# A change to a kernel

A Trainium2 kernel in Tile for eight cores. Each change is traced through the code before it is run; then its result is given, and at the end why.

## The inputs

From the reference program:

~~~python
D_MODEL = 1024
BATCH = 1
SEQ = 512
DEPTH = 2
CTX_LEN = 256
GRID_W = 64
MIX_WIDTH = D_MODEL
GLA_HEADS = 4
GLA_DV = MIX_WIDTH // 2 // GLA_HEADS
GLA_DK = GLA_DV // 2
GLA_RANK = 16
GLA_TAU = 16.0
GLA_CHUNK = 64
GLA_K_W = GLA_HEADS * GLA_DK
GLA_V_W = GLA_HEADS * GLA_DV
FOURIER_GROUPS = 4
FOURIER_WIDTH = MIX_WIDTH // 4
CONV_GROUPS = 4
CONV_WIDTH = MIX_WIDTH - GLA_V_W - FOURIER_WIDTH
CONV_K = 3
FFN_HIDDEN = -(-8 * D_MODEL // (3 * 256)) * 256
RMS_EPS = 1e-6
N_MOD = 6
STATE_COLS = GLA_K_W + GLA_V_W + 2 * GLA_RANK
IN_COLS = STATE_COLS + GLA_K_W + GLA_V_W + FOURIER_WIDTH + 3 * CONV_WIDTH
STATE_SPLITS = [GLA_K_W, GLA_K_W + GLA_V_W, GLA_K_W + GLA_V_W + GLA_RANK]
kernel_name = "hybrid_gla_fourier_conv_dit_block"
_drawn_inputs = setup_float32
def setup_float32(seed: int = 0) -> dict:
    key = jax.random.key(0)
    ks = jax.random.split(key, 24)
    f32 = jnp.float32
    D = D_MODEL
    def nrm(k, shape, scale):
        return jax.random.normal(k, shape, f32) * scale
    def gain(k, shape):
        return 1.0 + 0.05 * jax.random.normal(k, shape, f32)
    return {
        "x": nrm(ks[0], (BATCH, SEQ, D), 1.0),
        "c": nrm(ks[1], (BATCH, D), 1.0),
        "ctx": nrm(ks[2], (BATCH, CTX_LEN, D), 1.0),
        "c_ctx": nrm(ks[3], (D,), 1.0),
        "w_mod": nrm(ks[4], (DEPTH, D, N_MOD * D), 0.5 * D ** -0.5),
        "b_mod": nrm(ks[5], (DEPTH, N_MOD * D), 0.02),
        "g_mix_pre": gain(ks[6], (DEPTH, D)),
        "g_mix_post": gain(ks[7], (DEPTH, D)),
        "g_ffn_pre": gain(ks[8], (DEPTH, D)),
        "g_ffn_post": gain(ks[9], (DEPTH, D)),
        "w_in": nrm(ks[10], (DEPTH, D, IN_COLS), D ** -0.5),
        "w_dec_f": nrm(ks[11], (DEPTH, GLA_RANK, GLA_K_W), GLA_RANK ** -0.5),
        "b_dec_f": nrm(ks[12], (DEPTH, GLA_K_W), 0.1),
        "w_dec_b": nrm(ks[13], (DEPTH, GLA_RANK, GLA_K_W), GLA_RANK ** -0.5),
        "b_dec_b": nrm(ks[14], (DEPTH, GLA_K_W), 0.1),
        "gla_norm_w": gain(ks[15], (DEPTH, GLA_V_W)),
        "conv_w": nrm(ks[16], (DEPTH, CONV_K, CONV_WIDTH), CONV_K ** -0.5),
        "conv_b": nrm(ks[17], (DEPTH, CONV_WIDTH), 0.02),
        "w_out": nrm(ks[18], (DEPTH, MIX_WIDTH, D), MIX_WIDTH ** -0.5),
        "w_ffn_in": nrm(ks[19], (DEPTH, D, 2 * FFN_HIDDEN), D ** -0.5),
        "w_ffn_out": nrm(ks[20], (DEPTH, FFN_HIDDEN, D), FFN_HIDDEN ** -0.5),
    }
def setup_float32(seed=0):
    import zlib
    import numpy as np
    out = dict(_drawn_inputs(seed))
    spreads = {}
    factors = {'ctx': 2.79,
     'c_ctx': 4.06,
     'g_mix_post': 3.214,
     'g_ffn_post': 3.18,
     'b_dec_f': 4.914,
     'b_dec_b': 4.862,
     'gla_norm_w': 5.357,
     'conv_b': 8.0}
    for name, (base, spread) in spreads.items():
        noise = np.random.default_rng([zlib.crc32(name.encode()), seed]).standard_normal(out[name].shape)
        drawn = base * np.exp(spread * noise) if base else spread * noise
        out[name] = __import__('jax').numpy.asarray(drawn.astype(out[name].dtype))
    for name, factor in factors.items():
        out[name] = (out[name] * factor).astype(out[name].dtype)
    return out
def setup_inputs():
    return {k: jnp.asarray(v).astype(jnp.bfloat16) for k, v in setup_float32(0).items()}
~~~

## The kernel

This version passes the check below. Parts that the changes do not touch are left out, as marked.

~~~python
import math
import numpy as np
import ml_dtypes
import concourse.bass as bass
from concourse import mybir
from concourse.kernels.custom_comms.mesh import tile_mesh_einops_device
DT = mybir.dt
BF = DT.bfloat16
F32 = DT.float32
AF = mybir.ActivationFunctionType
OP = mybir.AluOpType
GROUPS = [list(range(8))]
ALL = ("core_a", "core_b", "hbm")
HEAD = ("core_a", "core_b")
EPS = 1e-6
KT = 8
NS = 22
# ... lines 18 to 28 left out
def _consts():
    p = np.arange(128)
    j, i = p[:, None], p[None, :]
    same = (j // 64) == (i // 64)
# ... lines 33 to 40 stand in the diff
    parts["cum_f"] = same * (jc <= ic) * s
    parts["cum_b"] = same * (jc >= ic) * s
    parts["rem_f"] = same * (jc > ic) * s
    parts["rem_b"] = same * (jc < ic) * s
    parts["msk_f"] = same * (jc <= ic) * 1.0
    parts["msk_b"] = same * (jc >= ic) * 1.0
# ... lines 47 to 51 left out
    for nm, fn in (("dftc", np.cos), ("dfts", lambda a: -np.sin(a))):
# ... lines 53 to 58 left out
        parts[nm] = m.reshape(128, 512)
# ... lines 60 to 71 left out
def _pos():
    n, dim, gw = 512, 1024, 64
    row = np.repeat(np.arange(n // gw), gw).astype(np.float32)
# ... lines 75 to 82 left out
def kernel(tc, ins, outs):
    nc = tc.nc
    out = outs[0]
    cst_np, coff = _consts()
    cst_d = nc.inline_tensor(cst_np, name="cst_tab")
    dft_d = nc.inline_tensor(_dft512(), name="dft_tab")
    pos_d = nc.inline_tensor(_pos(), name="pos_tab")
    V, S, T, G = nc.vector, nc.scalar, nc.tensor, nc.gpsimd
    def dma(o, i):
        nc.sync.dma_start(out=o, in_=i)
    with tc.sbuf_pool(name="sb", bufs=1) as sb, tc.sbuf_pool(name="wk", bufs=1) as wk, tc.psum_pool(
        name="ps", bufs=8
    ) as psp:
# ... lines 96 to 116 stand in the diff
        rows2 = sb.tile([112, 128], BF, name="rows2")
        nc.scalar.dma_start(out=rows2[96:104, :], in_=ins["c"][0, :].rearrange("(k p) -> k p", p=128))
        nc.scalar.dma_start(out=rows2[104:112, :], in_=ins["c_ctx"][:].rearrange("(k p) -> k p", p=128))
        nc.scalar.dma_start(out=rows2[0:96, :], in_=ins["b_mod"][:, :].rearrange("l (q p) -> (l q) p", p=128))
# ... lines 121 to 137 left out
        wA = [sb.tile([128, KT, 160], BF, name=f"wA{l}") for l in range(2)]
        wQ = [sb.tile([128, KT, 64], BF, name=f"wQ{l}") for l in range(2)]
        wC = [sb.tile([128, KT, 128], BF, name=f"wC{l}") for l in range(2)]
        wRt = sb.tile([128, KT, 512], BF, name="wR")
        wR = [wRt, wRt]
        wKQ = [sb.tile([128, 2, KT, 2, 64], BF, name=f"wKQ{l}") for l in range(2)]
        wOt = sb.tile([128, KT, 1024], BF, name="wO", tag="wO")
        wO = [wOt, wOt]
        wFt = sb.tile([128, KT, 704], BF, name="wF")
        wF = [wFt, wFt]
        w2t = sb.tile([128, NS, 1024], BF, name="w2")
# ... lines 149 to 203 stand in the diff
            for i, (b, n) in enumerate(FB):
                for h in range(2):
                    tdma(
                        wF[l][:, :, 352 * h + 128 * i : 352 * h + 128 * i + n],
                        w[l, :, bass.ds(2816 * h + b + pid * n, n)].rearrange("(k p) c -> p k c", p=128),
                    )
        def load_ffn2(l):
            w = ins["w_ffn_out"]
# ... lines 212 to 226 stand in the diff
        par2 = sb.tile([128, 112], F32, name="par2")
        V.tensor_copy(par2[:], rp2[:])
        e0 = sb.tile([128, 16], F32, name="e0")
        S.activation(e0[:], par2[:, 96:112], AF.Tanh, scale=0.5)
        V.tensor_scalar(e0[:], e0[:], 0.5, 0.5, OP.mult, OP.add)
        sc = sb.tile([128, 2, KT], BF, name="sc")
        V.tensor_mul(sc[:].rearrange("p a k -> p (a k)"), e0[:], par2[:, 96:112])
        par = sb.tile([128, 72], F32, name="par")
        def small_params():
# ... lines 236 to 241 stand in the diff
        xtp = ps([128, KT, 96], BF)
        for k in range(KT):
            T.transpose(xtp[:, k, :], xt[:, 128 * k : 128 * k + 128], ident[0:96, 0:96])
        for nm in ("c", "x"):
            st = streams[nm]
            tl = st["tl"]
            res = sb.tile([128, KT, tl], F32, name=f"res_{nm}")
            if nm == "x":
                V.tensor_add(res[:], xtp[:, :, 0:64], pos[:])
            else:
# ... lines 252 to 267 stand in the diff
            w, nq, r0 = ((wm1, 2, 0), (wm2, 4, 16))[part]
            mp = ps([128, nq, 2])
            for q in range(nq):
                for k in range(KT):
                    T.matmul(
                        mp[:, q, :],
                        w[l][:, k, 128 * q : 128 * q + 128],
                        sc[:, :, k],
                        start=(k == 0),
                        stop=(k == KT - 1),
                    )
            ml = sb.tile([128, nq * 2], F32, name=f"ml{l}{part}")
            V.tensor_copy(ml[:], mp[:].rearrange("p q c -> p (q c)"))
            mg = sb.tile([128, 8, nq * 2], F32, name=f"mg{l}{part}")
            tile_mesh_einops_device(
                tc, mg[:], ml[:], repeat="R p f -> S p R f", replica_groups=GROUPS, stream="m"
# ... lines 284 to 295 stand in the diff
            for si in range(2):
                if what == "pre":
                    A = sb.tile([128, KT], F32, name=f"cA{l}{si}{sub}")
                    gpre = par[:, 32 * sub + 8 * l : 32 * sub + 8 * l + 8]
                    V.scalar_tensor_tensor(A[:], m[:, b + 8 : b + 16, si], 1.0, gpre, OP.add, OP.mult)
                    coef[l][si, sub, "A"] = A[:]
                    coef[l][si, sub, "B"] = m[:, b : b + 8, si]
                else:
                    Gt = sb.tile([128, KT], F32, name=f"cG{l}{si}{sub}")
                    gpost = par[:, 16 + 32 * sub + 8 * l : 16 + 32 * sub + 8 * l + 8]
                    V.tensor_mul(Gt[:], m[:, b + 16 : b + 24, si], gpost)
                    coef[l][si, sub, "G"] = Gt[:]
        def bk(ap, tl):
# ... lines 309 to 367 stand in the diff
            def hk(k):
                return H[:, k, :, :]
            vt = wk.tile([128, nt, 64], BF, name=f"vt_{nm}")
# ... lines 371 to 410 stand in the diff
            for m in range(nt):
                for d, nmd in enumerate(("rem_f", "rem_b")):
# ... lines 413 to 465 stand in the diff
                        p_[:],
                        wKQ[l][:, wi, k, :, :].rearrange("p d c -> p (d c)"),
                        hk(k),
# ... lines 469 to 480 stand in the diff
                        T.matmul(
                            gm[64 * d : 64 * d + 64, 128 * m : 128 * m + 128],
                            lg[:, m, 64 * d : 64 * d + 64],
                            C(f"{nmm}_{dn}"),
                            start=True,
                            stop=True,
                        )
                for sc_ in scales:
# ... lines 489 to 497 stand in the diff
                for m in range(nt):
                    cs = slice(128 * m, 128 * m + 128)
                    T.matmul(
                        sp[:, m, :],
                        kn[64 * d : 64 * d + 64, cs],
                        qp[64 * d : 64 * d + 64, cs],
                        start=True,
                        stop=True,
                    )
# ... lines 507 to 515 stand in the diff
                T.matmul(op_[:, cs], vt[:, m, :], Ps[0][:, m, :], start=True, stop=False)
                T.matmul(op_[:, cs], vt[:, m, :], Ps[1][:, m, :], start=False, stop=False)
# ... lines 518 to 542 stand in the diff
            V.scalar_tensor_tensor(
# ... lines 544 to 561 stand in the diff
            h = st["h"]
            rp_ = ps([128, 4, tl])
            for a in range(4):
                for k in range(KT):
                    T.matmul(
                        rp_[:, a, :],
                        wR[l][:, k, a : 512 : 4],
                        h[:, k, :],
                        start=(k == 0),
                        stop=(k == KT - 1),
# ... lines 572 to 582 stand in the diff
            fp = ps([128, 2, tl])
            for j in range(2):
                n = 0
                for a, dn in enumerate(("dftc", "dfts")):
                    for b in range(2):
                        T.matmul(
# ... lines 589 to 595 left out
            yf = wk.tile([128, 2, tl], BF, name=f"yf_{nm}")
            V.tensor_copy(yf[:], fp[:])
# ... lines 598 to 620 stand in the diff
            for i, M in enumerate((128, 128, 96)):
# ... lines 622 to 634 stand in the diff
                hp = sb.tile([M, 8, tl], BF, name=f"hp{i}_{nm}")
                V.scalar_tensor_tensor(
                    hp[:].rearrange("p S t -> p (S t)"), pa[:], 0.5, e[:], OP.mult, OP.mult
# ... lines 638 to 678 stand in the diff
        load_r(1)
        y = mix_out(c, 0)
# ... lines 681 to 694 stand in the diff
        y = ffn_out(c, 0)
# ... lines 696 to 722 stand in the diff
~~~

## The check

Each version is built for the chip and then run in the instruction-level simulator with its race detector on. The run must end, and the outputs must be finite and agree with the reference within bounds. A version can fail by a data race, a semaphore race, a deadlock, NaN or inf, wrong values, a read of memory that it has not written, or a refusal by the build. The simulator fills memory that was never written with NaN and refuses most reads of bytes that still belong to an earlier tile. Tile gives a tile its slot at its first write; tiles of one tag take their slots in the order in which the code first writes them, while other ready work may be reordered; a deadlock over slots is found when the kernel is built.

## Change 1, to the kernel above

~~~diff
--- before.py
+++ after.py
@@ -33,8 +33,13 @@
     jc, ic = j % 64, i % 64
     parts = {}
     parts["ident"] = np.eye(128)
-    parts["ones"] = np.ones((128, 128))
-    parts["blk32"] = ((j // 32) == (i // 32)).astype(float)
+    parts["ones"] = np.full((128, 128), 1.0 / 1024)
+    parts["blk32"] = ((j // 32) == (i // 32)) / 128.0
+    e = np.zeros((128, 128))
+    e[0] = np.asarray(EPS, ml_dtypes.bfloat16).astype(float)
+    e[1] = EPS - e[0]
+    parts["eps"] = e
+    parts["one"] = np.ones((128, 64))
     s = -1.0 / 16.0
     parts["mid_f"] = same * ((jc <= ic) * 1.0 - (jc <= 31)) * s
     parts["mid_b"] = same * ((jc >= ic) * 1.0 - (jc >= 32)) * s
@@ -96,21 +101,45 @@
         def ps(shape, dtype=F32):
             return psp.tile(shape, dtype, name="pst", tag="ps")
         NCST = cst_np.shape[1]
+        NC0 = coff["mid_f"][0]
         cst = sb.tile([128, NCST], BF, name="cst")
-        dma(cst[:], cst_d[:, :])
+        dma(cst[:, 0:NC0], cst_d[:, 0:NC0])
         def C(nm):
             o, w = coff[nm]
             return cst[:, o : o + w]
         pid = nc.sync.partition_id()
         wm1 = [sb.tile([128, KT, 256], BF, name="wm1", tag="wm1"), None]
         wm2 = [sb.tile([128, KT, 512], BF, name="wm2", tag="wm2"), None]
+        hist, gates = [], []
+        def after(d, i, why):
+            tc.add_manual_dep(
+                d.ins,
+                i.ins.name,
+                mybir.DependencyInfo(mybir.DependencyClass.Sync, mybir.DependencyReason.DATA),
+                reason=why,
+            )
+        def gate(i):
+            gates.append(i)
+        def tdma(o, i, depth=3):
+            d = nc.sync.dma_start(out=o, in_=i)
+            if len(hist) >= depth:
+                after(d, hist[-depth], "bound the weight loads in flight")
+            while gates:
+                after(d, gates.pop(), "keep the weight loads behind the exchanges")
+            hist.append(d)
         def load_mod1(l):
-            dma(wm1[l][:], ins["w_mod"][l, :, bass.ds(pid * 256, 256)].rearrange("(k p) c -> p k c", p=128))
+            for h in range(2):
+                tdma(
+                    wm1[l][:, 4 * h : 4 * h + 4, :],
+                    ins["w_mod"][l, 512 * h : 512 * h + 512, bass.ds(pid * 256, 256)].rearrange(
+                        "(k p) c -> p k c", p=128
+                    ),
+                )
         def load_mod2(l):
-            for h in range(2):
-                dma(
-                    wm2[l][:, 4 * h : 4 * h + 4, :],
-                    ins["w_mod"][l, 512 * h : 512 * h + 512, bass.ds(2048 + pid * 512, 512)].rearrange(
+            for h in range(4):
+                tdma(
+                    wm2[l][:, 2 * h : 2 * h + 2, :],
+                    ins["w_mod"][l, 256 * h : 256 * h + 256, bass.ds(2048 + pid * 512, 512)].rearrange(
                         "(k p) c -> p k c", p=128
                     ),
                 )
@@ -149,55 +178,48 @@
         w2 = [w2t, w2t]
         wdec = [sb.tile([33, 128], BF, name=f"wdec{l}") for l in range(2)]
         dft = sb.tile([128, 2, 4, 512], BF, name="dft")
-        hist = []
-        def tdma(o, i, depth=4):
-            d = nc.sync.dma_start(out=o, in_=i)
-            if len(hist) >= depth:
-                tc.add_manual_dep(
-                    d.ins,
-                    hist[-depth].ins.name,
-                    mybir.DependencyInfo(mybir.DependencyClass.Sync, mybir.DependencyReason.DATA),
-                    reason="bound the weight loads in flight",
-                )
-            hist.append(d)
         def load_in(l):
             w = ins["w_in"]
             hd = pid // 2
             def src(o, n):
                 return w[l, :, bass.ds(o, n)].rearrange("(k p) c -> p k c", p=128)
             V.memset(wdec[l][0:32, :], 0.0)
-            dma(wC[l][:, :, 32:64], w[l, :, 768:800].rearrange("(k p) c -> p k c", p=128))
+            tdma(wC[l][:, :, 32:64], w[l, :, 768:800].rearrange("(k p) c -> p k c", p=128))
             G.dma_start(out=wdec[l][0:16, 0:64], in_=ins["w_dec_f"][l, :, :])
             G.dma_start(out=wdec[l][16:32, 64:128], in_=ins["w_dec_b"][l, :, :])
             G.dma_start(out=wdec[l][32:33, 0:64], in_=ins["b_dec_f"][l : l + 1, :])
             G.dma_start(out=wdec[l][32:33, 64:128], in_=ins["b_dec_b"][l : l + 1, :])
-            dma(wC[l][:, :, 0:32], src(1824 + pid * 32, 32))
-            dma(wC[l][:, :, 64:96], src(2080 + pid * 32, 32))
-            dma(wC[l][:, :, 96:128], src(2336 + pid * 32, 32))
-            dma(wA[l][:, :, 0:64], src(256 + pid * 64, 64))
-            dma(wA[l][:, :, 64:128], src(hd * 64, 64))
-            dma(wA[l][:, :, 128:160], src(1568 + pid * 32, 32))
-            dma(wQ[l][:, :, :], src(800 + hd * 64, 64))
+            tdma(wC[l][:, :, 0:32], src(1824 + pid * 32, 32))
+            tdma(wC[l][:, :, 64:96], src(2080 + pid * 32, 32))
+            tdma(wC[l][:, :, 96:128], src(2336 + pid * 32, 32))
+            tdma(wA[l][:, :, 0:64], src(256 + pid * 64, 64))
+            tdma(wA[l][:, :, 64:128], src(hd * 64, 64))
+            tdma(wA[l][:, :, 128:160], src(1568 + pid * 32, 32))
+            tdma(wQ[l][:, :, :], src(800 + hd * 64, 64))
+        def dup_kq(l):
             for d in range(2):
                 V.tensor_copy(wKQ[l][:, 0, :, d, :], wA[l][:, :, 64:128])
                 V.tensor_copy(wKQ[l][:, 1, :, d, :], wQ[l][:, :, :])
         def load_r(l):
-            for hh in range(2):
+            for hh in range(4):
                 tdma(
-                    wR[l][:, 4 * hh : 4 * hh + 4, :],
-                    ins["w_in"][l, 512 * hh : 512 * hh + 512, 1056:1568].rearrange("(k p) c -> p k c", p=128),
+                    wR[l][:, 2 * hh : 2 * hh + 2, :],
+                    ins["w_in"][l, 256 * hh : 256 * hh + 256, 1056:1568].rearrange("(k p) c -> p k c", p=128),
                 )
         def load_dft():
             dd = dft_d[:, :].rearrange("p (a k n) -> p a k n", a=2, k=4)
             for a in range(2):
-                tdma(dft[:, a, :, :], dd[:, a, :, :])
+                for h in range(2):
+                    tdma(dft[:, a, 2 * h : 2 * h + 2, :], dd[:, a, 2 * h : 2 * h + 2, :])
         def load_out(l):
             w = ins["w_out"]
-            tdma(wO[l][:, 6:8, :], w[l, 768:1024, :].rearrange("(q a) n -> q a n", a=2))
-            tdma(wO[l][:, 4:6, :], w[l, 512:768, :].rearrange("(j p) n -> p j n", p=128))
+            for h in range(2):
+                hs = slice(512 * h, 512 * h + 512)
+                tdma(wO[l][:, 6:8, hs], w[l, 768:1024, hs].rearrange("(q a) n -> q a n", a=2))
+                tdma(wO[l][:, 4:6, hs], w[l, 512:768, hs].rearrange("(j p) n -> p j n", p=128))
             g = w[l, 0:512, :].rearrange("(q a) n -> q a n", a=4)
-            for h in range(2):
-                tdma(wO[l][:, 2 * h : 2 * h + 2, :], g[:, 2 * h : 2 * h + 2, :])
+            for a in range(4):
+                tdma(wO[l][:, a, :], g[:, a, :])
         FB = ((0, 128), (1024, 128), (2048, 96))
         def load_ffn(l):
             w = ins["w_ffn_in"]
@@ -212,15 +234,10 @@
             for i, (b, n) in enumerate(FB):
                 na_ = n // 16
                 sv = w[l, b : b + 8 * n, :].rearrange("(q a) n -> q a n", a=na_)
-                for a in range(0, na_, 2):
-                    tdma(w2[l][:, 8 * i + a : 8 * i + a + 2, :], sv[:, a : a + 2, :])
+                for a in range(na_):
+                    tdma(w2[l][:, 8 * i + a, :], sv[:, a, :])
         load_in(0)
-        load_mod2(0)
-        load_dft()
-        load_r(0)
-        load_out(0)
-        load_ffn(0)
-        load_ffn2(0)
+        dma(cst[:, NC0:NCST], cst_d[:, NC0:NCST])
         ident = C("ident")
         rp2 = ps([128, 112], BF)
         T.transpose(rp2[:], rows2[:], ident[0:112, 0:112])
@@ -236,6 +253,7 @@
             rp = ps([128, 72], BF)
             T.transpose(rp[:], rows[:], ident[0:72, 0:72])
             V.tensor_copy(par[:], rp[:])
+            V.tensor_scalar(par[:, 0:64], par[:, 0:64], 0.375, None, OP.mult)
         streams = {}
         for nm, tl in (("c", 32), ("x", 64)):
             streams[nm] = dict(nm=nm, tl=tl, T=8 * tl, nt=tl // 16, nch=tl // 8, si=1 if nm == "c" else 0)
@@ -252,16 +270,14 @@
                 V.tensor_copy(res[:], xtp[:, :, 64:96])
             st["res"] = res
             nt = st["nt"]
-            st["vblk"] = sb.tile([128, nt, 128], BF, name=f"vblk_{nm}")
-            G.memset(st["vblk"][:], 0.0)
             st["lra"] = sb.tile([33, 8 * tl], BF, name=f"lra_{nm}")
             V.memset(st["lra"][32:33, :], 1.0)
             ns = st["nch"] + (1 if nm == "c" else 0)
             st["ns"] = ns
             st["d0"] = sb.tile([128, 64, ns], F32, name=f"d0_{nm}")
-            st["d1"] = sb.tile([128, 64, ns], F32, name=f"d1_{nm}")
             G.memset(st["d0"][:], 0.0)
-            G.memset(st["d1"][:], 0.0)
+        zero = sb.tile([128, 64], BF, name="zero")
+        V.memset(zero[:], 0.0)
         coef = [{}, {}]
         modt = [sb.tile([128, 48, 2], F32, name=f"modt{l}") for l in range(2)]
         def mod_part(l, part):
@@ -284,12 +300,13 @@
             )
             nr = 8 * nq
             bm = par2[:, 48 * l + r0 : 48 * l + r0 + nr]
-            V.tensor_tensor(
+            st_ = V.tensor_tensor(
                 modt[l][:, r0 : r0 + nr, :],
                 mg[:].rearrange("p R (q c) -> p (R q) c", c=2),
                 bm.unsqueeze(2).to_broadcast([128, nr, 2]),
                 OP.add,
             )
+            return st_
         def coefs(l, sub, what):
             m = modt[l]
             b = 24 * sub
@@ -309,59 +326,76 @@
             return ap.unsqueeze(2).to_broadcast([128, KT, tl])
         def bt(ap, tl):
             return ap.unsqueeze(1).to_broadcast([128, KT, tl])
-        def rsqrt(out, ssum, n, tl, nm):
-            m = wk.tile([128, tl], F32, name=f"rm_{nm}")
-            V.tensor_scalar(m[:], ssum, 1.0 / n, EPS, OP.mult, OP.add)
+        def rsqrt(out, m, tl, nm):
             y = wk.tile([128, tl], DT.int32, name=f"ry_{nm}")
-            V.tensor_scalar(y[:], m[:].bitcast(DT.int32), -0.5, 1597463007.0, OP.mult, OP.add)
+            V.tensor_scalar(y[:], m.bitcast(DT.int32), -0.5, 1597463007.0, OP.mult, OP.add)
             yf = y[:].bitcast(F32)
             t = wk.tile([128, tl], F32, name=f"rt_{nm}")
-            V.tensor_tensor(t[:], m[:], yf, OP.mult)
+            V.tensor_tensor(t[:], m, yf, OP.mult)
             V.tensor_tensor(t[:], t[:], yf, OP.mult)
-            V.scalar_tensor_tensor(m[:], t[:], -10.0 / 3.0, t[:], OP.add, OP.mult)
-            V.tensor_scalar(m[:], m[:], 0.375, 1.875, OP.mult, OP.add)
-            V.tensor_tensor(out, m[:], yf, OP.mult)
-        def rstd_of(src, st):
+            V.scalar_tensor_tensor(t[:], t[:], -10.0 / 3.0, t[:], OP.add, OP.mult)
+            V.scalar_tensor_tensor(out, t[:], 5.0, yf, OP.add, OP.mult)
+        def halves(st):
+            return (slice(0, 4), slice(4, 8)) if st["nm"] == "x" else (slice(0, 8),)
+        def mean_sq(srcs, st):
             tl = st["tl"]
+            sp = ps([128, tl])
+            T.matmul(sp[:], C("eps")[0:2, :], C("one")[0:2, 0:tl], start=True, stop=False)
             sq = wk.tile([128, KT, tl], BF, name=f"sq_{st['nm']}")
-            S.activation(sq[:], src, AF.Square)
-            sp = ps([128, tl])
-            for k in range(KT):
-                T.matmul(sp[:], C("ones"), sq[:, k, :], start=(k == 0), stop=(k == KT - 1))
-            r = wk.tile([128, tl], F32, name=f"rstd_{st['nm']}")
-            rsqrt(r[:], sp[:], 1024, tl, st["nm"])
+            k0 = 0
+            for src, n in srcs:
+                S.activation(sq[:, k0 : k0 + n, :], src, AF.Square)
+                for k in range(k0, k0 + n):
+                    T.matmul(sp[:], C("ones"), sq[:, k, :], start=False, stop=(k == KT - 1))
+                k0 += n
+            return sp
+        def rstd(sp, st):
+            r = wk.tile([128, st["tl"]], F32, name=f"rstd_{st['nm']}")
+            rsqrt(r[:], sp[:], st["tl"], st["nm"])
             return r
+        def bkn(ap, tl, ks):
+            a = ap[:, ks]
+            return a.unsqueeze(2).to_broadcast([128, a.shape[1], tl])
+        def btn(ap, tl, ks):
+            return ap.unsqueeze(1).to_broadcast([128, ks.stop - ks.start, tl])
         def pre_stats(st):
-            st["r"] = rstd_of(st["res"][:], st)
-        def pre_apply(st, l, sub):
+            return mean_sq([(st["res"][:, ks, :], ks.stop - ks.start) for ks in halves(st)], st)
+        def pre_apply(st, sp, l, sub, early=True):
             tl, nm = st["tl"], st["nm"]
             A, B = coef[l][st["si"], sub, "A"], coef[l][st["si"], sub, "B"]
             xs = wk.tile([128, KT, tl], F32, name=f"xs_{nm}", tag=f"big_{nm}", bufs=2)
-            V.tensor_tensor(xs[:], st["res"][:], bk(A, tl), OP.mult)
-            V.tensor_tensor(xs[:], xs[:], bt(st["r"][:], tl), OP.mult)
+            if not early:
+                r = rstd(sp, st)
+            for ks in halves(st):
+                V.tensor_tensor(xs[:, ks, :], st["res"][:, ks, :], bkn(A, tl, ks), OP.mult)
+            if early:
+                r = rstd(sp, st)
             h = sb.tile([128, KT, tl], BF, name=f"h_{nm}")
             H = sb.tile([128, KT, 8, tl], BF, name=f"H_{nm}")
-            for q in range(2):
-                ks = slice(4 * q, 4 * q + 4)
-                V.tensor_tensor(
-                    h[:, ks, :], xs[:, ks, :], B[:, ks].unsqueeze(2).to_broadcast([128, 4, tl]), OP.add
-                )
+            for q, ks in enumerate(halves(st)):
+                V.tensor_tensor(xs[:, ks, :], xs[:, ks, :], btn(r[:], tl, ks), OP.mult)
+                V.tensor_tensor(h[:, ks, :], xs[:, ks, :], bkn(B, tl, ks), OP.add)
                 tile_mesh_einops_device(
-                    tc, H[:, ks, :, :], h[:, ks, :], repeat="R p k t -> S p k R t", replica_groups=GROUPS, stream=nm
+                    tc, H[:, ks, :, :], h[:, ks, :], repeat="R p k t -> S p k R t", replica_groups=GROUPS,
+                    stream=f"{nm}{q}",
                 )
             st["h"], st["H"] = h, H
         def pre_norm(st, l, sub):
-            pre_stats(st)
-            pre_apply(st, l, sub)
-        def post_norm(st, l, sub, y):
+            pre_apply(st, pre_stats(st), l, sub)
+        def post_norm(st, l, sub, ysrc, last=None):
             tl = st["tl"]
             Gt = coef[l][st["si"], sub, "G"]
             ys = wk.tile([128, KT, tl], F32, name=f"ys_{st['nm']}", tag=f"big_{st['nm']}", bufs=2)
-            V.tensor_tensor(ys[:], y[:], bk(Gt, tl), OP.mult)
-            r = rstd_of(y[:], st)
-            V.tensor_tensor(ys[:], ys[:], bt(r[:], tl), OP.mult)
-            V.tensor_tensor(st["res"][:], st["res"][:], ys[:], OP.add)
-        def mixer(st, l, state_only):
+            n = KT // len(ysrc)
+            for i, y in enumerate(ysrc):
+                ks = slice(n * i, n * i + n)
+                V.tensor_tensor(ys[:, ks, :], y[:], bkn(Gt, tl, ks), OP.mult)
+            r = rstd(mean_sq([(y[:], n) for y in ysrc], st), st)
+            for ks in halves(st):
+                V.tensor_tensor(ys[:, ks, :], ys[:, ks, :], btn(r[:], tl, ks), OP.mult)
+                dst = st["res"] if last is None else last
+                V.tensor_tensor(dst[:, ks, :], st["res"][:, ks, :], ys[:, ks, :], OP.add)
+        def mixer(st, l, state_only, started=None):
             nm, tl, Tn, nt, nch, ns = st["nm"], st["tl"], st["T"], st["nt"], st["nch"], st["ns"]
             H = st["H"]
             rpt = 128 // tl
@@ -371,40 +405,38 @@
             ut = wk.tile([128, nt, 32], BF, name=f"ut_{nm}")
             kt_ = wk.tile([128, nt, 64], BF, name=f"ktok_{nm}")
             wid = 128 if state_only else 160
-            if not state_only:
-                t3 = ps([128, Tn])
+            c0, c1 = (32, 64) if state_only else (0, 128)
+            t3 = ps([c1 - c0, Tn])
+            for k in range(KT):
+                i = T.matmul(t3[:], wC[l][:, k, c0:c1], hk(k), start=(k == 0), stop=(k == KT - 1))
+                if k == 0 and started:
+                    started(i)
+            V.tensor_copy(st["lra"][0:32, :], t3[32 - c0 : 64 - c0, :])
+            tps = []
+            def tok(m):
+                if m % 2 == 0:
+                    tps.append(ps([128, 2, wid]))
                 for k in range(KT):
-                    T.matmul(t3[:], wC[l][:, k, :], hk(k), start=(k == 0), stop=(k == KT - 1))
-                t3s = wk.tile([128, Tn], BF, name=f"t3s_{nm}")
-                S.activation(t3s[:], t3[:], AF.Copy)
-                V.tensor_copy(st["lra"][0:32, :], t3[32:64, :])
-            else:
-                t3 = ps([32, Tn])
-                for k in range(KT):
-                    T.matmul(t3[:], wC[l][:, k, 32:64], hk(k), start=(k == 0), stop=(k == KT - 1))
-                V.tensor_copy(st["lra"][0:32, :], t3[:])
+                    T.matmul(
+                        tps[-1][:, m % 2, :],
+                        H[:, k, rpt * m : rpt * m + rpt, :].rearrange("p R t -> p (R t)"),
+                        wA[l][:, k, 0:wid],
+                        start=(k == 0),
+                        stop=(k == KT - 1),
+                    )
+            tok(0)
             gp = ps([128, nt, 128])
             for m in range(nt):
                 T.matmul(gp[:, m, :], st["lra"][:, 128 * m : 128 * m + 128], wdec[l][:], start=True, stop=True)
             lg = wk.tile([128, nt, 128], BF, name=f"lg_{nm}")
             S.activation(lg[:], gp[:], AF.Softplus, scale=-1.0)
-            for m0 in range(0, nt, 2):
-                tp = ps([128, 2, wid])
-                for mm in range(2):
-                    m = m0 + mm
-                    for k in range(KT):
-                        T.matmul(
-                            tp[:, mm, :],
-                            H[:, k, rpt * m : rpt * m + rpt, :].rearrange("p R t -> p (R t)"),
-                            wA[l][:, k, 0:wid],
-                            start=(k == 0),
-                            stop=(k == KT - 1),
-                        )
-                sl = slice(m0, m0 + 2)
-                S.activation(vt[:, sl, :], tp[:, :, 0:64], AF.Copy)
+            S.preload_act_table_set("exp_and_others")
+            for m in range(1, nt):
+                tok(m)
+            for j, tp in enumerate(tps):
+                sl = slice(2 * j, 2 * j + 2)
                 S.activation(kt_[:, sl, :], tp[:, :, 64:128], AF.Copy)
-                V.tensor_copy(st["vblk"][0:64, sl, 0:64], tp[0:64, :, 0:64])
-                V.tensor_copy(st["vblk"][64:128, sl, 64:128], tp[64:128, :, 0:64])
+                V.tensor_copy(vt[:, sl, :], tp[:, :, 0:64])
                 if not state_only:
                     V.tensor_copy(ut[:, sl, :], tp[:, :, 128:160])
             ul = ps([128, nt, 128])
@@ -413,53 +445,18 @@
                     T.matmul(
                         ul[:, m, 64 * d : 64 * d + 64], C(nmd), lg[:, m, 64 * d : 64 * d + 64], start=True, stop=True
                     )
-            e4 = wk.tile([128, nt, 2, 64], BF, name=f"e4_{nm}")
-            S.activation(e4[:].rearrange("p m d c -> p m (d c)"), ul[:], AF.Exp)
-            V.tensor_tensor(e4[:], e4[:], kt_[:].unsqueeze(2).to_broadcast([128, nt, 2, 64]), OP.mult)
             gl = ps([128, nch])
             for m in range(nt):
                 T.matmul(gl[0:64, 2 * m : 2 * m + 2], lg[:, m, 0:64], C("ind_f"), start=True, stop=True)
                 o = nch - 2 - 2 * m
                 T.matmul(gl[64:128, o : o + 2], lg[:, m, 64:128], C("ind_b"), start=True, stop=True)
-            dec = wk.tile([128, nch], F32, name=f"dec_{nm}")
-            S.activation(dec[:], gl[:], AF.Exp)
-            G.tensor_copy(
-                st["d0"][:, :, 1:ns], dec[:, 0 : ns - 1].unsqueeze(1).to_broadcast([128, 64, ns - 1])
-            )
-            ds = ps([128, nch, 64])
-            for n in range(nch):
-                m, par_ = n // 2, n % 2
-                for d in range(2):
-                    sl = n if d == 0 else nch - 1 - n
-                    T.matmul(
-                        ds[64 * d : 64 * d + 64, sl, :],
-                        e4[:, m, d, :],
-                        st["vblk"][:, m, 64 * par_ : 64 * par_ + 64],
-                        start=True,
-                        stop=True,
-                    )
-            V.tensor_copy(st["d1"][:, :, 1:ns], ds[:, 0 : ns - 1, :].rearrange("p s v -> p v s"))
-            if nm == "x":
-                V.tensor_copy(st["d1"][:, :, 0], streams["c"]["sfin"])
-            Sd = wk.tile([128, 64, ns], BF, name=f"S_{nm}")
-            V.tensor_tensor_scan(
-                Sd[:].rearrange("p v s -> p (v s)"),
-                st["d0"][:].rearrange("p v s -> p (v s)"),
-                st["d1"][:].rearrange("p v s -> p (v s)"),
-                0.0,
-                OP.mult,
-                OP.add,
-            )
-            if nm == "c":
-                st["sfin"] = Sd[:, :, ns - 1]
-            if state_only:
-                return
-            Sc = wk.tile([128, nch, 64], BF, name=f"Sc_{nm}")
-            S.activation(Sc[0:64], Sd[0:64, :, 0:nch].rearrange("p v s -> p s v"), AF.Copy)
-            for n in range(nch):
-                V.tensor_copy(Sc[64:128, n, :], Sd[64:128, :, nch - 1 - n])
-            kq = []
-            for wi, scl in ((0, 1.0), (1, 0.125)):
+            e4 = wk.tile([128, nt, 2, 64], BF, name=f"e4_{nm}")
+            S.activation(e4[:].rearrange("p m d c -> p m (d c)"), ul[:], AF.Exp)
+            S.activation(
+                st["d0"][:, :, 1:ns], gl[:, 0 : ns - 1].unsqueeze(1).to_broadcast([128, 64, ns - 1]), AF.Exp
+            )
+            V.tensor_tensor(e4[:], e4[:], kt_[:].unsqueeze(2).to_broadcast([128, nt, 2, 64]), OP.mult)
+            def proj(wi, scl):
                 p_ = ps([128, Tn])
                 for k in range(KT):
                     T.matmul(
@@ -469,12 +466,11 @@
                         start=(k == 0),
                         stop=(k == KT - 1),
                     )
-                s_ = wk.tile([128, Tn], BF, name=f"kq{len(kq)}_{nm}")
+                s_ = wk.tile([128, Tn], BF, name=f"kq{wi}_{nm}")
                 S.activation(s_[:], p_[:], AF.Copy, scale=scl)
-                kq.append(s_)
-            ks, qs = kq
+                return s_
             es = []
-            for nmm, scales in (("mid", (1.0, -1.0)), ("cum", (1.0,))):
+            def gexp(nmm, scales):
                 gm = ps([128, Tn])
                 for m in range(nt):
                     for d, dn in enumerate("fb"):
@@ -489,9 +485,63 @@
                     e = wk.tile([128, Tn], BF, name=f"ex{len(es)}_{nm}")
                     S.activation(e[:], gm[:], AF.Exp, scale=sc_)
                     es.append(e)
-            for e, b in zip(es, (qs, ks, qs)):
-                V.tensor_tensor(e[:], e[:], b[:], OP.mult)
+            if not state_only:
+                P1 = sb.tile([128, 8, tl], BF, name=f"P1_{nm}")
+                P2 = sb.tile([32, 8, tl], BF, name=f"P2_{nm}")
+                P1f = P1[:].rearrange("p S t -> p (S t)")
+                t3s = wk.tile([128, Tn], BF, name=f"t3s_{nm}")
+                S.activation(t3s[:], t3[:], AF.Copy)
+                ks = proj(0, 1.0)
+                gexp("mid", (1.0, -1.0))
+                z = wk.tile([32, Tn], BF, name=f"z_{nm}")
+                ac = wk.tile([32, Tn], BF, name=f"ac_{nm}")
+                cw = 64 + 4 * l
+                V.tensor_tensor(z[:], t3s[64:96, :], t3s[96:128, :], OP.mult)
+                V.tensor_scalar(ac[:], z[:], par[0:32, cw + 1 : cw + 2], par[0:32, cw + 3 : cw + 4], OP.mult, OP.add)
+            ds = ps([128, 64, ns])
+            init = streams["c"]["sfin"] if nm == "x" else zero[:]
+            T.matmul(ds[:, :, 0], C("ident"), init, start=True, stop=True)
+            for n in range(nch):
+                m, p0 = n // 2, 64 * (n % 2)
+                for d in range(2):
+                    sl = (n if d == 0 else nch - 1 - n) + 1
+                    if sl < ns:
+                        T.matmul(
+                            ds[64 * d : 64 * d + 64, :, sl],
+                            e4[p0 : p0 + 64, m, d, :],
+                            vt[p0 : p0 + 64, m, :],
+                            start=True,
+                            stop=True,
+                        )
+            Sd = wk.tile([128, 64, ns], BF, name=f"S_{nm}")
+            V.tensor_tensor_scan(
+                Sd[:].rearrange("p v s -> p (v s)"),
+                st["d0"][:].rearrange("p v s -> p (v s)"),
+                ds[:].rearrange("p v s -> p (v s)"),
+                0.0,
+                OP.mult,
+                OP.add,
+            )
+            if nm == "c":
+                st["sfin"] = Sd[:, :, ns - 1]
+            if state_only:
+                return
+            qs = proj(1, 0.125)
+            gexp("cum", (1.0,))
             qp, kn, qg = es
+            V.tensor_tensor(kn[:], kn[:], ks[:], OP.mult)
+            V.tensor_tensor(qp[:], qp[:], qs[:], OP.mult)
+            fo = ps([128, Tn])
+            nf = 1 if nm == "x" else 2
+            for a in range(2):
+                for m in range(nt):
+                    T.matmul(
+                        fo[64 + 32 * a : 96 + 32 * a, :],
+                        ut[:, m, :],
+                        dft[:, a, m, 0 : 512 : nf],
+                        start=(m == 0),
+                        stop=(m == nt - 1),
+                    )
             Ps = []
             for d, dn in enumerate("fb"):
                 sp = ps([128, nt, 128])
@@ -507,9 +557,18 @@
                 P_ = wk.tile([128, nt, 128], BF, name=f"P{d}_{nm}")
                 V.tensor_tensor(P_[:], sp[:], C(f"msk_{dn}").unsqueeze(1).to_broadcast([128, nt, 128]), OP.mult)
                 Ps.append(P_)
-            P1 = sb.tile([128, 8, tl], BF, name=f"P1_{nm}")
-            P2 = sb.tile([32, 8, tl], BF, name=f"P2_{nm}")
-            P1f = P1[:].rearrange("p S t -> p (S t)")
+            V.tensor_tensor(qg[:], qg[:], qs[:], OP.mult)
+            S.activation(P1f[64:128, :], fo[64:128, :], AF.Copy, scale=1.0 / math.sqrt(Tn * 64))
+            def a2a(dst, src, a, nmp):
+                tile_mesh_einops_device(
+                    tc, dst, src, rearrange="R (p a) S t -> S (R p) a t", sizes={"a": a},
+                    replica_groups=GROUPS, stream=f"{nm}{nmp}",
+                )
+            Yc = sb.tile([128, 2, tl], BF, name=f"Yc_{nm}")
+            Yf = sb.tile([128, 4, tl], BF, name=f"Yf_{nm}")
+            Yo = sb.tile([128, 4, tl], BF, name=f"Yo_{nm}")
+            a2a(Yf[:, 0:2, :], P1[64:96, :, :], 2, "p0")
+            a2a(Yf[:, 2:4, :], P1[96:128, :, :], 2, "p1")
             op_ = ps([64, Tn])
             for m in range(nt):
                 cs = slice(128 * m, 128 * m + 128)
@@ -518,25 +577,17 @@
                 for q in range(2):
                     n = 2 * m + q
                     c2 = slice(64 * n, 64 * n + 64)
-                    T.matmul(op_[:, c2], Sc[:, n, :], qg[:, c2], start=False, stop=(q == 1))
+                    for d in range(2):
+                        hd_ = slice(64 * d, 64 * d + 64)
+                        T.matmul(
+                            op_[:, c2],
+                            Sd[hd_, :, n if d == 0 else nch - 1 - n],
+                            qg[hd_, c2],
+                            start=False,
+                            stop=(q == 1 and d == 1),
+                        )
             V.tensor_copy(P1f[0:64, :], op_[:])
-            fo = ps([128, Tn])
-            nf = 1 if nm == "x" else 2
-            for a in range(2):
-                for m in range(nt):
-                    T.matmul(
-                        fo[64 + 32 * a : 96 + 32 * a, :],
-                        ut[:, m, :],
-                        dft[:, a, m, 0 : 512 : nf],
-                        start=(m == 0),
-                        stop=(m == nt - 1),
-                    )
-            S.activation(P1f[64:128, :], fo[64:128, :], AF.Copy, scale=1.0 / math.sqrt(Tn * 64))
-            z = wk.tile([32, Tn], BF, name=f"z_{nm}")
-            ac = wk.tile([32, Tn], BF, name=f"ac_{nm}")
-            cw = 64 + 4 * l
-            V.tensor_tensor(z[:], t3s[64:96, :], t3s[96:128, :], OP.mult)
-            V.tensor_scalar(ac[:], z[:], par[0:32, cw + 1 : cw + 2], par[0:32, cw + 3 : cw + 4], OP.mult, OP.add)
+            a2a(Yo[:], P1[0:64, :, :], 4, "p2")
             V.scalar_tensor_tensor(
                 ac[:, 1:Tn], z[:, 0 : Tn - 1], par[0:32, cw : cw + 1], ac[:, 1:Tn], OP.mult, OP.add
             )
@@ -544,18 +595,7 @@
                 ac[:, 0 : Tn - 1], z[:, 1:Tn], par[0:32, cw + 2 : cw + 3], ac[:, 0 : Tn - 1], OP.mult, OP.add
             )
             V.tensor_tensor(P2[:].rearrange("p S t -> p (S t)"), ac[:], t3s[0:32, :], OP.mult)
-            def a2a(dst, src, a):
-                tile_mesh_einops_device(
-                    tc, dst, src, rearrange="R (p a) S t -> S (R p) a t", sizes={"a": a},
-                    replica_groups=GROUPS, stream=nm,
-                )
-            Yc = sb.tile([128, 2, tl], BF, name=f"Yc_{nm}")
-            Yf = sb.tile([128, 4, tl], BF, name=f"Yf_{nm}")
-            Yo = sb.tile([128, 4, tl], BF, name=f"Yo_{nm}")
-            a2a(Yc[:], P2[:], 2)
-            a2a(Yf[:, 0:2, :], P1[64:96, :, :], 2)
-            a2a(Yf[:, 2:4, :], P1[96:128, :, :], 2)
-            a2a(Yo[:], P1[0:64, :, :], 4)
+            a2a(Yc[:], P2[:], 2, "p3")
             st["Yc"], st["Yf"], st["Yo"] = Yc, Yf, Yo
         def gate_r(st, l):
             nm, tl = st["nm"], st["tl"]
@@ -572,11 +612,29 @@
                     )
             e = wk.tile([128, 4, tl], F32, name=f"re_{nm}")
             S.activation(e[:], rp_[:], AF.Tanh, scale=0.5)
+            S.preload_act_table_set("softplus_and_others")
             V.scalar_tensor_tensor(e[:], e[:], 1.0, rp_[:], OP.add, OP.mult)
             sr = wk.tile([128, 4, tl], BF, name=f"sr_{nm}")
             gw = gnw[:, l, :].unsqueeze(2).to_broadcast([128, 4, tl])
-            V.scalar_tensor_tensor(sr[:], e[:], 0.5, gw, OP.mult, OP.mult)
+            V.scalar_tensor_tensor(sr[:], e[:], 0.1875, gw, OP.mult, OP.mult)
             st["sr"] = sr
+        def acc(st, nslot, w, rhs, parts):
+            tl = st["tl"]
+            ys = [ps([128, ks.stop - ks.start, tl]) for ks in halves(st)]
+            seen = 0
+            for part in parts:
+                for ks, y in zip(halves(st), ys):
+                    for o in range(ks.start, ks.stop):
+                        for n, k in enumerate(part):
+                            T.matmul(
+                                y[:, o - ks.start, :],
+                                w[:, k, 128 * o : 128 * o + 128],
+                                rhs(k),
+                                start=(seen + n == 0),
+                                stop=(seen + n == nslot - 1),
+                            )
+                seen += len(part)
+            return ys
         def mix_out(st, l):
             nm, tl = st["nm"], st["tl"]
             Yo, Yf, Yc = st["Yo"], st["Yf"], st["Yc"]
@@ -598,23 +656,18 @@
             sq = wk.tile([128, 4, tl], BF, name=f"osq_{nm}")
             S.activation(sq[:], Yo[:], AF.Square)
             sp = ps([128, tl])
+            T.matmul(sp[:], C("eps")[0:2, :], C("one")[0:2, 0:tl], start=True, stop=False)
             for a in range(4):
-                T.matmul(sp[:], C("blk32"), sq[:, a, :], start=(a == 0), stop=(a == 3))
-            r = wk.tile([128, tl], F32, name=f"orstd_{nm}")
-            rsqrt(r[:], sp[:], 128, tl, nm)
+                T.matmul(sp[:], C("blk32"), sq[:, a, :], start=False, stop=(a == 3))
             yg = wk.tile([128, 4, tl], BF, name=f"yg_{nm}")
             V.tensor_tensor(yg[:], Yo[:], st["sr"][:], OP.mult)
+            r = wk.tile([128, tl], F32, name=f"orstd_{nm}")
+            rsqrt(r[:], sp[:], tl, nm)
             V.tensor_tensor(yg[:], yg[:], r[:].unsqueeze(1).to_broadcast([128, 4, tl]), OP.mult)
-            rhs = [yg[:, a, :] for a in range(4)] + [yf[:, 0, :], yf[:, 1, :], Yc[:, 0, :], Yc[:, 1, :]]
-            order = [6, 7, 4, 5, 0, 1, 2, 3]
-            y = ps([128, KT, tl])
-            for o in range(KT):
-                for n, k in enumerate(order):
-                    T.matmul(
-                        y[:, o, :], wO[l][:, k, 128 * o : 128 * o + 128], rhs[k], start=(n == 0), stop=(n == 7)
-                    )
-            return y
-        def ffn_in(st, l):
+            def rhs(k):
+                return yg[:, k, :] if k < 4 else yf[:, k - 4, :] if k < 6 else Yc[:, k - 6, :]
+            return acc(st, 8, wO[l], rhs, [[4, 5, 6, 7], [0, 1, 2, 3]])
+        def ffn_in(st, l, started=None):
             nm, tl, Tn = st["nm"], st["tl"], st["T"]
             H = st["H"]
             Hs = sb.tile([128, NS, tl], BF, name=f"Hs_{nm}")
@@ -622,13 +675,15 @@
                 pa, pu = ps([M, Tn]), ps([M, Tn])
                 for p_, base in ((pa, 0), (pu, 352)):
                     for k in range(KT):
-                        T.matmul(
+                        mmi = T.matmul(
                             p_[:],
                             wF[l][:, k, base + 128 * i : base + 128 * i + M],
                             H[:, k, :, :],
                             start=(k == 0),
                             stop=(k == KT - 1),
                         )
+                if i == 0 and started:
+                    started(mmi)
                 e = wk.tile([M, Tn], F32, name=f"fe_{nm}", tag=f"big_{nm}", bufs=2)
                 S.activation(e[:], pa[:], AF.Tanh, scale=0.5)
                 V.scalar_tensor_tensor(e[:], e[:], 1.0, pu[:], OP.add, OP.mult)
@@ -638,41 +693,43 @@
                 )
                 tile_mesh_einops_device(
                     tc, Hs[:, 8 * i : 8 * i + M // 16, :], hp[:], rearrange="R (p a) S t -> S (R p) a t",
-                    sizes={"p": 16}, replica_groups=GROUPS, stream=nm,
+                    sizes={"p": 16}, replica_groups=GROUPS, stream=f"{nm}h{i}",
                 )
             st["Hs"] = Hs
         def ffn_out(st, l):
-            tl = st["tl"]
-            y = ps([128, KT, tl])
-            for o in range(KT):
-                for s in range(NS):
-                    T.matmul(
-                        y[:, o, :],
-                        w2[l][:, s, 128 * o : 128 * o + 128],
-                        st["Hs"][:, s, :],
-                        start=(s == 0),
-                        stop=(s == NS - 1),
-                    )
-            return y
+            hs = st["Hs"]
+            return acc(
+                st, NS, w2[l], lambda k: hs[:, k, :], [list(range(8)), list(range(8, 16)), list(range(16, 22))]
+            )
         c, x = streams["c"], streams["x"]
-        mod_part(0, 0)
+        got = mod_part(0, 0)
+        gate(got)
+        load_r(0)
+        load_mod2(0)
+        load_dft()
         small_params()
-        pre_stats(c)
-        pre_stats(x)
+        spc, spx = pre_stats(c), pre_stats(x)
         coefs(0, 0, "pre")
-        pre_apply(c, 0, 0)
-        pre_apply(x, 0, 0)
+        pre_apply(c, spc, 0, 0)
+        pre_apply(x, spx, 0, 0)
+        dup_kq(0)
+        gate_r(c, 0)
+        gate_r(x, 0)
+        def loads_c(i):
+            gate(i)
+            load_out(0)
+        def loads_x(i):
+            gate(i)
+            load_ffn(0)
+            load_ffn2(0)
+        mixer(c, 0, False, loads_c)
         mod_part(0, 1)
+        mixer(x, 0, False, loads_x)
         coefs(0, 0, "post")
         coefs(0, 1, "pre")
         coefs(0, 1, "post")
-        for l in (1,):
-            wm1[l] = sb.tile([128, KT, 256], BF, name="wm1", tag="wm1")
-            wm2[l] = sb.tile([128, KT, 512], BF, name="wm2", tag="wm2")
-        mixer(c, 0, False)
-        gate_r(c, 0)
-        mixer(x, 0, False)
-        gate_r(x, 0)
+        wm1[1] = sb.tile([128, KT, 256], BF, name="wm1", tag="wm1")
+        wm2[1] = sb.tile([128, KT, 512], BF, name="wm2", tag="wm2")
         load_mod1(1)
         load_mod2(1)
         load_in(1)
@@ -681,14 +738,14 @@
         post_norm(c, 0, 0, y)
         pre_norm(c, 0, 1)
         y = mix_out(x, 0)
-        load_out(1)
         post_norm(x, 0, 0, y)
         pre_norm(x, 0, 1)
+        load_out(1)
         ffn_in(c, 0)
         ffn_in(x, 0)
-        load_ffn(1)
         mod_part(1, 0)
         mod_part(1, 1)
+        dup_kq(1)
         for sub in range(2):
             coefs(1, sub, "pre")
             coefs(1, sub, "post")
@@ -696,27 +753,31 @@
         post_norm(c, 0, 1, y)
         pre_norm(c, 1, 0)
         y = ffn_out(x, 0)
-        load_ffn2(1)
         post_norm(x, 0, 1, y)
         pre_norm(x, 1, 0)
+        gate_r(x, 1)
         mixer(c, 1, True)
-        mixer(x, 1, False)
-        gate_r(x, 1)
+        def loads_1(i):
+            gate(i)
+            load_ffn(1)
+            load_ffn2(1)
+        mixer(x, 1, False, loads_1)
         y = mix_out(x, 1)
         post_norm(x, 1, 0, y)
         pre_norm(x, 1, 1)
         ffn_in(x, 1)
         y = ffn_out(x, 1)
-        post_norm(x, 1, 1, y)
         xb = sb.tile([128, KT, 64], BF, name="xb")
-        V.tensor_copy(xb[:], x["res"][:])
-        tp = ps([64, 1024], BF)
-        for k in range(KT):
-            T.transpose(tp[:, 128 * k : 128 * k + 128], xb[:, k, :], ident)
+        post_norm(x, 1, 1, y, xb)
         xo = sb.tile([64, 1024], BF, name="xo", tag="xt")
-        S.activation(xo[:], tp[:], AF.Copy)
-        og = sb.tile([64, 8, 1024], BF, name="og", tag="wO")
-        tile_mesh_einops_device(
-            tc, og[:], xo[:], repeat="R t f -> S t R f", replica_groups=GROUPS, stream="x"
-        )
-        dma(out[0, :, :].rearrange("(R t) f -> t R f", t=64), og[:])
+        og = sb.tile([64, 2, 8, 512], BF, name="og", tag="wO")
+        for q in range(2):
+            cs = slice(512 * q, 512 * q + 512)
+            tp = ps([64, 512], BF)
+            for k in range(4):
+                T.transpose(tp[:, 128 * k : 128 * k + 128], xb[:, 4 * q + k, :], ident)
+            S.activation(xo[:, cs], tp[:], AF.Copy)
+            tile_mesh_einops_device(
+                tc, og[:, q], xo[:, cs], repeat="R t f -> S t R f", replica_groups=GROUPS, stream=f"x{q}"
+            )
+            dma(out[0, :, cs].rearrange("(R t) f -> t R f", t=64), og[:, q])
~~~

### Trace

1. The hunks, in order:
- Constants: `ones` becomes 1/1024 and `blk32` becomes 1/128. New `eps` [128,128] and `one` [128,64] sit before `mid_f`.
- Loads: the `cst` load is split at `NC0`. `tdma` moves up with depth 3, `after` and `gate`. The weight loads are cut finer and `dup_kq` is split out.
- Parameters: `par[:, 0:64]` is scaled by 0.375. `vblk` and `d1` go, `zero` comes.
- Norms: `rsqrt` reads PSUM, `mean_sq` seeds with `eps`, and `halves` splits x in two. The mesh calls get more stream names.
- Mixer: `tok`, `ds` [128,64,ns] with an initial state, direct `Sd` operands for `op_`, earlier exchanges.
- `acc` replaces the single `y` tile in `mix_out` and `ffn_out`, looping over parts outside outputs.
- Main order: gates at matmuls, loads moved, a split final gather through `og` in tag `wO`.

2. Constants. `C("eps")[0:2, :]` has K=2 and `C("one")[0:2, 0:tl]` is all ones, so each output is e[0]+e[1], which is EPS. The `sq` matmuls then add squares times 1/1024. The `blk32` path adds 4 slots × 32 partitions times 1/128. Both factors are exact in bf16. The lines that lay out `coff` are left out; the first DMA covers every column below `mid_f`. That closes.

3. Does the new `rsqrt` lose a factor? The old result was 0.375(t² − 10t/3 + 5)y. The new one is (t² − 10t/3 + 5)y, larger by 8/3. `gpre` is `par[:, 32*sub+8*l …]` and `gpost` is 16 columns further, all within 0:64, and that range takes 0.375. The gate scalar goes from 0.5 to 0.1875, which is 0.5 × 0.375. The convolution columns start at 64 and are untouched. The factor is restored. Each VectorE instruction takes at most one PSUM tensor (`m`), which is legal.

4. Loads and gates. `gate(got)` ties `load_r(0)` to the add in `mod_part(0,0)`, whose `wm1` load is older. `loads_c` hangs `load_out(0)` on the first matmul of `mixer(c,0)`, which needs `wC` and H, not `wO`. `loads_x` hangs the FFN loads on the x mixer, and `ffn_in` comes later. `loads_1` follows `ffn_out(x,0)`, so `wF` and `w2` are past their last layer-0 readers. No printed gate waits on a consumer of its own load. `dup_kq(0)` follows `load_in(0)`, and `dup_kq(1)` follows `load_in(1)`. No cycle appears.

5. State path. For c, nt=2, nch=4 and ns=5, so `ds` takes 64·5·4 = 1280 bytes. For x, nch=8 and ns=8, giving 2048 bytes, exactly a bank. Slot 0 gets `zero` or `sfin`. With d=0 and n=0, sl=1. For x with n=7, sl=8 is skipped by `if sl < ns`. With d=1, n=0 skips and n=7 gives sl=1. Every slot 1..7 is written for both halves before the scan. Each matmul is a complete group (`start=True, stop=True`), so clearing the bank's bits loses no data. `d0` slot 0 stays zero from its memset and the rest comes from `gl[:, 0:ns-1]`. The values are right.

6. Do two row tiles share a bank? In `ds`, `e4[p0 : p0 + 64, …]` uses partitions 0–63 and then 64–127, and both write `ds[64*d …]`, the same bank and quadrants. In `op_`, `Sd[hd_, …]` with d=0 and d=1 accumulates into the same `op_[:, c2]`. The removed code had K=128 in both places. The Trainium skill's PSUM page says that writes from different row tiles of one tiling mode into one bank and quadrant can collide, and software must separate them. Queue order does not suffice here. This is a real hazard on the chip; whether the simulator's detector models it, the Trainium skill does not say. It remains a possible conflict.

7. Mixer order. `tok(0)` takes one PSUM tile for m=0 and 1, 2·160·4 = 1280 bytes, and its two column groups finish one after the other. `es` ends as mid(+1), mid(−1), cum, matching `qp, kn, qg`. `P1[64:128]` is written by the `fo` copy before the two `Yf` exchanges, and `P1[0:64]` before the `Yo` exchange. `Sd[hd_, :, nch-1-n]` for d=1 matches the index that the removed `Sc` copy used. Those places hold.

8. `acc` in `mix_out`, for c. `halves` gives one slice, so `ys` is one tile [128,8,32], 1024 bytes in one bank. Part 0 is [4,5,6,7], seen=0:
- o=0: k=4 has `start=True`, k=5..7 have `start=False`. Columns 0–31 hold the Fourier and convolution sum, bits set.
- o=1: k=4 has `start=True` into columns 32–63 of the same bank.
- The same happens through o=7.
Part 1 is [0,1,2,3], seen=4: `start=(seen + n == 0)` is false for all, and `stop` comes at n=3.

9. What is the state of o=0's bits when part 1 comes back? The Trainium skill's PSUM page says that a starting matmul clears the written bits, not the data, over the whole 2 KiB bank on the quadrants written. A later matmul without start then overwrites where the bit is clear. The start of o=1 therefore clears columns 0–31, o=2 clears 0–63 again, and o=7 leaves only columns 224–255 set. In part 1, k=0 at o=0 finds clear bits and overwrites; k=1..3 then add. The part-0 sum for o=0..6 is gone. Only o=7 is whole.

10. Could the old loop have had the same shape? It ran all eight k of one o, with stop at n=7, before the next o. Each group closed before the next start, so clearing was harmless. The new part-outer order leaves eight groups open at once, and no line in `acc` starts only the first matmul of the bank.

11. For x the two tiles hold [128,4,64] each. Within each tile o=1..3 clear o=0..2, so six of eight output blocks lose Fourier and convolution. In `ffn_out` the parts are slots 0–7, 8–15 and 16–21. Part 1's first matmul at o=0 overwrites part 0, setting the bits again; part 2 then adds. All blocks but the last in each bank lose slots 0–7, over a third of the FFN sum. All numbers stay finite, and `post_norm` rescales wrong vectors rather than repairing them.

12. The rest. `og` is 2·8·512·2 = 16384 bytes per partition, the same as `wO`'s 8·1024·2. `xb` is filled by `post_norm(..., xb)` in both halves before the transposes. `par` is scaled before `coefs`. Nothing more is found.

13. Weighing. Two faults stand. The row tiles sharing a bank in `ds` and `op_` come earlier but depend on overlap and on the detector. The lost partial sums in `acc` occur on the chip on every schedule, since matmuls write PSUM in issue order, and change most of the mixer and FFN outputs in both layers. The forecast is a run that ends with finite outputs that disagree with the reference.

Verdict before the run: it gives wrong values (chance of passing: 20 in 100).

### Result

The version failed with a data race.

~~~text
concourse.bass_interp.WorkerRaceCondition: Worker process crashed during simulation: 1 (exit code 1), 2 (exit code 1), 3 (exit code 1), 4 (exit code 1), 5 (exit code 1), 6 (exit code 1), 7 (exit code 1), 8 (exit code 1)
Worker 1 raised bass_rust.PsumBankConflict: PSUM bank conflict (core 0): PE WRITE(pst_493) and the earlier PE WRITE(pst_493) both use PSUM bank 3, partitions 0-31, and nothing orders them: the earlier instruction is PE instruction #328 and engine PE is only synchronized with PE instructions through #276. PSUM collision: two Tensor Engine matmuls from different row tiles (stationary operands at SBUF partitions 0 and 64, tiling mode 64x64) write the same PSUM bank quadrant (partitions 0-63 and 0-63) without ordering. The PE array runs different row tiles of one tiling mode concurrently; on trn2  [cut]
Prior Instruction I-495 :  PE Matmult out=[dt.float32@pst_493_set+1:[[320, 64], [5, 64]]] in=[dt.bfloat16@vt_c_404_set:[[128, 64], [1, 64]], dt.bfloat16@e4_c_461_set:[[256, 64], [1, 64]]] start_tensor_calc=True stop_tensor_calc=True tile_size=(64, 64) tile_position=(0, 0) ldweights=False  layer=timed_kernel
Current Instruction I-497 :  PE Matmult out=[dt.float32@pst_493_set+2:[[320, 64], [5, 64]]] in=[dt.bfloat16@vt_c_404_set+8192:[[128, 64], [1, 64]], dt.bfloat16@e4_c_461_set+16384:[[256, 64], [1, 64]]] start_tensor_calc=True stop_tensor_calc=True tile_size=(64, 64) tile_position=(64, 0) ldweights=False  layer=timed_kernel
Prior Instruction Traceback:
File "kernel.py", line 725, in kernel
mixer(c, 0, False, loads_c)
File "kernel.py", line 509, in mixer
T.matmul(
~~~

## Trying a fix

Step 6 found this: in `mixer(c, 0)`, I-495 and I-497 write `pst_493`, which is `ds`, bank 3, from `e4` row tiles 0 and 64. `op_` repeats it. Both need 128-row contractions. Steps 8 to 11 hold too: the patch gives `acc` a bank-wide first group.

~~~diff
--- before.py
+++ after.py
@@ -271,4 +271,6 @@
             st["res"] = res
             nt = st["nt"]
+            st["vblk"] = sb.tile([128, nt, 128], BF, name=f"vblk_{nm}")
+            G.memset(st["vblk"][:], 0.0)
             st["lra"] = sb.tile([33, 8 * tl], BF, name=f"lra_{nm}")
             V.memset(st["lra"][32:33, :], 1.0)
@@ -277,5 +279,5 @@
             st["d0"] = sb.tile([128, 64, ns], F32, name=f"d0_{nm}")
             G.memset(st["d0"][:], 0.0)
-        zero = sb.tile([128, 64], BF, name="zero")
+        zero = sb.tile([128, 256], BF, name="zero")
         V.memset(zero[:], 0.0)
         coef = [{}, {}]
@@ -438,4 +440,6 @@
                 S.activation(kt_[:, sl, :], tp[:, :, 64:128], AF.Copy)
                 V.tensor_copy(vt[:, sl, :], tp[:, :, 0:64])
+                V.tensor_copy(st["vblk"][0:64, sl, 0:64], vt[0:64, sl, :])
+                V.tensor_copy(st["vblk"][64:128, sl, 64:128], vt[64:128, sl, :])
                 if not state_only:
                     V.tensor_copy(ut[:, sl, :], tp[:, :, 128:160])
@@ -500,5 +504,5 @@
                 V.tensor_scalar(ac[:], z[:], par[0:32, cw + 1 : cw + 2], par[0:32, cw + 3 : cw + 4], OP.mult, OP.add)
             ds = ps([128, 64, ns])
-            init = streams["c"]["sfin"] if nm == "x" else zero[:]
+            init = streams["c"]["sfin"] if nm == "x" else zero[:, 0:64]
             T.matmul(ds[:, :, 0], C("ident"), init, start=True, stop=True)
             for n in range(nch):
@@ -509,6 +513,6 @@
                         T.matmul(
                             ds[64 * d : 64 * d + 64, :, sl],
-                            e4[p0 : p0 + 64, m, d, :],
-                            vt[p0 : p0 + 64, m, :],
+                            e4[:, m, d, :],
+                            st["vblk"][:, m, p0 : p0 + 64],
                             start=True,
                             stop=True,
@@ -527,4 +531,8 @@
             if state_only:
                 return
+            Sc = wk.tile([128, nch, 64], BF, name=f"Sc_{nm}")
+            S.activation(Sc[0:64], Sd[0:64, :, 0:nch].rearrange("p v s -> p s v"), AF.Copy)
+            for n in range(nch):
+                V.tensor_copy(Sc[64:128, n, :], Sd[64:128, :, nch - 1 - n])
             qs = proj(1, 0.125)
             gexp("cum", (1.0,))
@@ -578,13 +586,5 @@
                     n = 2 * m + q
                     c2 = slice(64 * n, 64 * n + 64)
-                    for d in range(2):
-                        hd_ = slice(64 * d, 64 * d + 64)
-                        T.matmul(
-                            op_[:, c2],
-                            Sd[hd_, :, n if d == 0 else nch - 1 - n],
-                            qg[hd_, c2],
-                            start=False,
-                            stop=(q == 1 and d == 1),
-                        )
+                    T.matmul(op_[:, c2], Sc[:, n, :], qg[:, c2], start=False, stop=(q == 1))
             V.tensor_copy(P1f[0:64, :], op_[:])
             a2a(Yo[:], P1[0:64, :, :], 4, "p2")
@@ -622,4 +622,6 @@
             tl = st["tl"]
             ys = [ps([128, ks.stop - ks.start, tl]) for ks in halves(st)]
+            for y in ys:
+                T.matmul(y[:].rearrange("p k t -> p (k t)"), C("ident"), zero[:], start=True, stop=False)
             seen = 0
             for part in parts:
@@ -631,5 +633,5 @@
                                 w[:, k, 128 * o : 128 * o + 128],
                                 rhs(k),
-                                start=(seen + n == 0),
+                                start=False,
                                 stop=(seen + n == nslot - 1),
                             )
~~~

`ds` and `op_` then use all 128 rows in every matmul, with zeros in `vblk` separating the chunks. `acc` opens each 256-column tile once with zeros, so no later start clears a partial sum. `vblk`, `Sc` and the wider `zero` take less space than the removed `d1`, `vblk` and `Sc` did. The main risk is a hidden fault in the new exchange streams or load order, which the first run never reached. Chance of passing: 77 in 100.

The patched version stopped with an error in the simulator.

~~~text
concourse.bass_interp.WorkerFailure: Worker process crashed during simulation: 6 (exit code 1), 7 (exit code 1)
Worker 6 raised RuntimeError: I-1022: start=False matmul into pst_984 outside an open accumulation group in that PSUM bank (none started, already stopped, or the data belongs to another group): missing start=True?
(The other workers' errors are in this exception's `raised`, and on stderr.)
~~~

### A second try, on top of the first

The run shows that the race is gone and that the patch to `acc` fell short: it opened one group per tile but kept one stop per output. Numbered from `pst_984`, as I-495 and I-497 were from `pst_493`, the zero matmul is 985. For one tile of eight outputs, as in `mix_out(c, 0)`, part 0 takes 986 to 1017, and part 1 at `o` = 0 takes 1018 to 1021. The last has `stop=(seen + n == nslot - 1)` true, which closes the bank's group. I-1022 is `o` = 1, `k` = 0 with `start=False`, so the message's case is "already stopped". `ffn_out` shares `acc`. The group must close once, after every output. A zero matmul over the whole tile does this whatever order the outputs take, because it overlaps all of them.

~~~diff
--- before.py
+++ after.py
@@ -634,7 +634,9 @@
                                 rhs(k),
                                 start=False,
-                                stop=(seen + n == nslot - 1),
+                                stop=False,
                             )
                 seen += len(part)
+            for y in ys:
+                T.matmul(y[:].rearrange("p k t -> p (k t)"), C("ident"), zero[:], start=False, stop=True)
             return ys
         def mix_out(st, l):
~~~

Each bank now has one start, 64 or 176 accumulating matmuls for c, half as many per x tile, and one stop that adds zero over all 256 columns. No output can meet a closed group, and no partial sum is cleared. No space is added. What remains open is whatever follows the first `acc`: the FFN exchanges, the layer-1 loads behind `loads_1`, and the split gather have not been shown to run cleanly. Chance of passing: 77 in 100.

The patched version passed the check.

With both patches the check reports no collision and the values agree, as the account of `ds`, `op_` and `acc` requires. Only the collision in `ds` was reported by a run; the one in `op_` and the lost sums in `acc` follow from the code. Nothing was run on a chip. The first try said that the first run never reached the new exchange streams or load order, which is too broad: `mixer(c, 0)` reads `H_c`, which was gathered on the new stream `c0`, and weights loaded by the new `tdma`. "Both need 128-row contractions" is too strong, since separate tiles per row position would also do. The patch gives up reading `Sd` directly in `op_`, restores `vblk` and `Sc`, and adds two zero matmuls per `acc` tile. No run tested these parts alone.

## Why change 1 failed

The deciding rule is on the Trainium skill's PSUM page and in the first message: different row tiles of one tiling mode may not write one bank and quadrant at once, and software must separate them. Before the change, `vblk` and `Sc` made every contraction there 128 rows high, so there was one row position. The page measured error 1004 on the chip for such writes from four fp32 columns per matmul; these have 64.

For `acc`, the same page makes a start clear the written bits of the whole bank. Before the change each output finished its sum before the next one started.

The second run adds a rule of the simulator: for matmuls issued as here, one with `start=False` needs an open group in its bank on the quadrants written, and a stop closes that group for every output in the bank on those quadrants. On the chip, by the same page, the stop has no observable effect, so that refusal alone is not a chip fault. The second patch therefore only satisfies the simulator's rule: its closing matmul adds zero, and the cure of the lost sums is the first patch's single start per tile.

The trace in hindsight. Step 6 found the exact pair and the right rule, but then left it as "a possible conflict". Step 13 went wrong by ranking it under `acc` as depending "on overlap and on the detector". The check states that a race detector is on and fails a data race. The printed loop has no wait between n=0 and n=1, and step 6 itself had said that queue order does not suffice. The `ds` matmuls also come before any `mix_out`, so this fault is met first.

Step 5's count of the slots and its account of the values hold; the row position of each operand is a separate question, which step 6 took up and left open.

The reasoning of steps 8 to 11 about the cleared bits follows from the PSUM page. The `acc` of change 1 was never reached, because the first run stopped at `ds` and the first try already replaced the starts. That try changed the starts and left the stops, although both belong to one group per bank; the patched version opens and closes the group once per tile.

To carry over. When a change cuts a matmul's contraction from 128 partitions to 64 or fewer, list the start partition of each stationary operand and the PSUM bank and quadrants it writes; two row positions of one tiling mode that write one bank and quadrant with neither a wait nor an explicit drain between them can collide, even on one engine's queue, and the check fails them. When several outputs in one bank are accumulated in turns, check the start for the whole bank on the quadrants written, and for the simulator the stop as well.
